# A change to a kernel

A Trainium2 kernel in Tile for eight cores. Each change is traced through the code before it is run; then its result is given, and at the end why.

## The inputs

From the reference program:

~~~python
D_MODEL = 1024
BATCH = 1
SEQ = 2048
DEPTH = 1
CHUNK = 64
N_HEADS_TOTAL = 16
HEAD_DIM = D_MODEL // N_HEADS_TOTAL
N_HEADS_A = 4
LEFT_CHUNKS = 8
BAND = (LEFT_CHUNKS + 1) * CHUNK
MAX_REL = 128
N_HEADS_B = 4
Q_BLOCK = 128
N_HEADS_C = 8
DECAY_LORA = D_MODEL // 16
AAA_LORA = D_MODEL // 16
GATE_LORA = D_MODEL // 8
WIDTH_A = N_HEADS_A * HEAD_DIM
WIDTH_B = N_HEADS_B * HEAD_DIM
WIDTH_C = N_HEADS_C * HEAD_DIM
MIX_WIDTH = WIDTH_A + WIDTH_B + WIDTH_C
COLS_A = 3 * WIDTH_A
COLS_B = 3 * WIDTH_B + N_HEADS_B
COLS_C = 3 * WIDTH_C + DECAY_LORA + AAA_LORA + GATE_LORA
IN_COLS = COLS_A + COLS_B + COLS_C
C_SPLITS = [int(s) for s in np.cumsum([WIDTH_C, WIDTH_C, WIDTH_C, DECAY_LORA, AAA_LORA])]
D_FF = ((8 * D_MODEL // 3 + 127) // 128) * 128
CONV_W = 3
RMS_EPS = 1e-6
LNX_EPS = 64e-5
NEG_INF = -1e30
kernel_name = "hybrid_chunked_fox_rwkv7_convglu"
_drawn_inputs = setup_float32
def setup_float32(seed: int = 0) -> dict:
    key = jax.random.key(0)
    ks = iter(jax.random.split(key, 32))
    nrm = lambda shape, s: jax.random.normal(next(ks), shape, jnp.float32) * s
    L = DEPTH
    return {
        "x": jax.random.normal(next(ks), (BATCH, SEQ, D_MODEL), jnp.float32),
        "mix_norm_g": 1.0 + nrm((L, D_MODEL), 0.02),
        "w_in": nrm((L, D_MODEL, IN_COLS), D_MODEL ** -0.5),
        "q_norm_a": 1.0 + nrm((L, HEAD_DIM), 0.02),
        "k_norm_a": 1.0 + nrm((L, HEAD_DIM), 0.02),
        "rel_bias": nrm((L, N_HEADS_A, 2 * MAX_REL + 1), 0.5),
        "q_norm_b": 1.0 + nrm((L, HEAD_DIM), 0.02),
        "k_norm_b": 1.0 + nrm((L, HEAD_DIM), 0.02),
        "forget_bias": 3.0 + nrm((L, N_HEADS_B), 0.5),
        "shift_mu": jax.random.uniform(next(ks), (L, COLS_C), jnp.float32),
        "w0": -2.0 + nrm((L, WIDTH_C), 0.5),
        "w2": nrm((L, DECAY_LORA, WIDTH_C), 0.5 * DECAY_LORA ** -0.5),
        "a0": nrm((L, WIDTH_C), 0.1),
        "a2": nrm((L, AAA_LORA, WIDTH_C), AAA_LORA ** -0.5),
        "g2": nrm((L, GATE_LORA, WIDTH_C), GATE_LORA ** -0.5),
        "k_k": 0.85 + nrm((L, N_HEADS_C, HEAD_DIM), 0.05),
        "k_a": 1.0 + nrm((L, N_HEADS_C, HEAD_DIM), 0.05),
        "r_k": nrm((L, N_HEADS_C, HEAD_DIM), 0.1),
        "lnx_g": 1.0 + nrm((L, WIDTH_C), 0.02),
        "lnx_b": nrm((L, WIDTH_C), 0.02),
        "w_out": nrm((L, MIX_WIDTH, D_MODEL), MIX_WIDTH ** -0.5),
        "ffn_norm_g": 1.0 + nrm((L, D_MODEL), 0.02),
        "w_up": nrm((L, D_MODEL, 2 * D_FF), D_MODEL ** -0.5),
        "conv_w": nrm((L, CONV_W, D_FF), CONV_W ** -0.5),
        "conv_b": nrm((L, D_FF), 0.02),
        "w_down": nrm((L, D_FF, D_MODEL), D_FF ** -0.5),
    }
def setup_float32(seed=0):
    import zlib
    import numpy as np
    out = dict(_drawn_inputs(seed))
    spreads = {}
    factors = {'mix_norm_g': 3.333,
     'q_norm_a': 8.0,
     'k_norm_a': 8.0,
     'rel_bias': 3.243,
     'q_norm_b': 8.0,
     'k_norm_b': 8.0,
     'w2': 2.832,
     'a0': 3.545,
     'k_k': 7.831,
     'lnx_g': 8.0,
     'lnx_b': 7.6,
     'ffn_norm_g': 3.843,
     'conv_b': 5.876}
    for name, (base, spread) in spreads.items():
        noise = np.random.default_rng([zlib.crc32(name.encode()), seed]).standard_normal(out[name].shape)
        drawn = base * np.exp(spread * noise) if base else spread * noise
        out[name] = __import__('jax').numpy.asarray(drawn.astype(out[name].dtype))
    for name, factor in factors.items():
        out[name] = (out[name] * factor).astype(out[name].dtype)
    return out
def setup_inputs():
    return {k: jnp.asarray(v).astype(jnp.bfloat16) for k, v in setup_float32(0).items()}
~~~

## The kernel

This version passes the check below. Parts that the changes do not touch are left out, as marked.

~~~python
from concourse import mybir
import concourse.bass as bass
from concourse.masks import make_identity
AF = mybir.ActivationFunctionType
OP = mybir.AluOpType
AX = mybir.AxisListType
bf = mybir.dt.bfloat16
f32 = mybir.dt.float32
NEG = -1e30
GROUPS = [list(range(8))]
EIGHT = ("core_a", "core_b", "hbm")
FOUR = ("core_a", "core_b")
def input_shard_spec():
    return {
        "rel_bias": (None, FOUR, None),
        "forget_bias": (None, FOUR),
        "w0": (None, EIGHT),
        "w2": (None, None, EIGHT),
        "a0": (None, EIGHT),
        "a2": (None, None, EIGHT),
        "g2": (None, None, EIGHT),
        "k_k": (None, EIGHT, None),
# ... lines 23 to 27 left out
def kernel(tc, ins, outs):
    nc = tc.nc
    T = 2048
    DC = 1024
# ... lines 32 to 34 left out
    def mm(out, l, r, start=True, stop=True):
        nc.tensor.matmul(out, l, r, start=start, stop=stop)
# ... lines 37 to 43 left out
    ps = est.enter_context(tc.psum_pool(name="ps", bufs=1))
    dr = est.enter_context(tc.tile_pool(name="dr", bufs=1, space=bass.MemoryType.DRAM))
    ACT = mybir.EngineType.Activation
    NOSYNC = mybir.DependencyInfo(mybir.DependencyClass.NoSync, mybir.DependencyReason.DATA)
    turn = [0]
    TAGB = {"r": 3, "s": 3, "o": 2}
    def pst(tag=None, dt=f32):
        if tag is None:
            tag = "rsorsors"[turn[0] % 8]
            turn[0] += 1
        return ps.tile([128, 512 if dt == f32 else 1024], dt, tag=tag, name="pst" + tag, bufs=TAGB[tag])
    def at(off, shape, dt, name, bufs=1):
        return big.tile(shape, dt, name=name, tag=name, offset=off, bufs=bufs)
    NF = 22
    FF = 2816
# ... lines 59 to 70 left out
    rr = at(R2 + 16384, [128, 1025], bf, "rr")
    wv = w_in.rearrange("(k p) c -> p k c", p=128)
    vrows = cst.tile([11, 128], bf, name="vrows")
    vrows2 = cst.tile([96, 128], bf, name="vrows2")
    grow = cst.tile([8, 128], bf, name="grow")
    lo, hi = slice(0, 64), slice(64, 128)
    def wload(eng, W, dst, width, src):
        eng.dma_start(out=W[:, :, dst:dst + width], in_=wv[:, :, src])
    def xload(h):
        for kt in range(8):
            nc.sync.dma_start(out=xT[:, kt, 16 + 1024 * h:16 + 1024 * h + 1024],
                              in_=x_d[1024 * h:1024 * h + 1024, 128 * kt:128 * kt + 128], transpose=True)
    CB = 1540
    v2 = lambda src: src.unsqueeze(0)
    SP = mybir.EngineType.SP
# ... lines 86 to 97 left out
    DVE = mybir.EngineType.DVE
    PE = mybir.EngineType.PE
    POOL = mybir.EngineType.Pool
# ... lines 101 to 112 left out
    ident = cst.tile([128, 128], bf, name="ident")
# ... lines 114 to 121 left out
    w2s = cst.tile([128, 64], bf, name="w2s")
    gd(out=w2s[0:64, :], in_=ins["w2"][0])
    gd(out=w2s[64:128, :], in_=ins["a2"][0])
    omr = cst.tile([128, 64], bf, name="omr")
    fb = cst.tile([128, 1], bf, name="fb")
    fbf = cst.tile([128, 1], f32, name="fbf")
    rows = cst.tile([128, 3, 64], bf, name="rows")
    g2s = cst.tile([128, 64], bf, name="g2s")
    tabr = at(RD + 12416, [1, 768], bf, "tabr")
    ext = dr.tile([1, 768], bf, name="ext")
    lev = {}
    def level_masks(ns):
      for n in ns:
          m = cst.tile([128, 128], bf, name=f"lev{n}")
          h = n // 2
          nc.gpsimd.memset(m[:], 0.0)
          v = m[:].rearrange("p (a b) -> p a b", b=n)
          nc.gpsimd.memset(v[:, :, 0:h], 1.0)
          nc.gpsimd.affine_select(out=v, in_=v, compare_op=OP.is_ge, fill=0.0, base=-h, pattern=[[-n, 128 // n], [0, n]], channel_multiplier=1)
          nc.gpsimd.affine_select(out=v, in_=v, compare_op=OP.is_ge, fill=0.0, base=n - 1, pattern=[[n, 128 // n], [0, n]], channel_multiplier=-1)
          nc.gpsimd.tensor_tensor(m[:], m[:], ident[:], op=OP.add)
          lev[n] = m
    nc.vector.memset(xT[:, :, 0:16], 0.0)
    ones = cst.tile([128, 128], bf, name="ones")
    nc.vector.memset(ones[:], 1.0)
    onef = cst.tile([128, 128], f32, name="onef")
    nc.vector.memset(onef[:], 1.0)
    epsb = cst.tile([128, 4], f32, name="epsb")
    nc.vector.memset(epsb[:, 0:1], 64e-5)
    nc.vector.memset(epsb[:, 1:2], 1e-6)
    blk = cst.tile([128, 128], bf, name="blk")
# ... lines 153 to 155 left out
    vf = cst.tile([128, 115], f32, name="vf")
    vo = cst.tile([128, 16], f32, name="vo")
    rkv = cst.tile([128, 2], bf, name="rkv")
    nc.vector.memset(rkv[:], 0.0)
    def fold(W, act=False):
        for kt in range(8):
            if act:
                nc.scalar.activation(W[:, kt, :], W[:, kt, :], AF.Copy, scale=vf[:, kt:kt + 1])
            else:
                nc.vector.tensor_scalar(W[:, kt, :], W[:, kt, :], vf[:, kt:kt + 1], None, op0=OP.mult)
    rTs = [cst.tile([128, 4], f32, name=f"rT{i}") for i in range(4)]
# ... lines 167 to 176 left out
    XO, PO, DO = RX + 22592, RX + 26688, RX + 29760
    vt = at(RX + 30592, [128, 16, 64], bf, "vt")
    rs = at(RX + 32640, [128, 1024], bf, "rs")
    ks = at(RX + 34688, [128, 1024], bf, "ks")
    rk = at(RX + 36736, [128, 1024], bf, "rk")
    was = at(RD + 14336, [128, T], bf, "was")
    fz = cst.tile([128, 16], f32, name="fz")
    xres = cst.tile([128, 8, 258], bf, name="xres")
    def proj(out, W, c0, rhs_of):
        for kt in range(8):
            mm(out, W[:, kt, c0:c0 + 128], rhs_of(kt), start=(kt == 0), stop=(kt == 7))
    def shift(dst, src, mcol, n0, n1):
        nc.vector.tensor_scalar(dst[:, n0:n1], src[:, 1 + n0:1 + n1], vo[:, mcol - 8:mcol - 7], None, op0=OP.mult)
        nc.vector.scalar_tensor_tensor(dst[:, n0:n1], src[:, n0:n1], vf[:, mcol:mcol + 1], dst[:, n0:n1], op0=OP.mult, op1=OP.add)
    def evac_rk(tb, prk):
        c0 = 512 * tb
        rb = rinv[:, 1 + c0:513 + c0]
        hf, o = tb // 2, (tb % 2) * 512
        nc.vector.tensor_tensor(kr[64 * hf:64 * hf + 64, 1 + o:513 + o], prk[64:128, :], rb[64:128, :], op=OP.mult)
        nc.vector.tensor_tensor(rr[64 * hf:64 * hf + 64, 1 + o:513 + o], prk[0:64, :], rb[0:64, :], op=OP.mult)
        if tb == 1:
            nc.vector.tensor_copy(kr[64:128, 0:1], kr[0:64, 1024:1025])
            nc.vector.tensor_copy(rr[64:128, 0:1], rr[0:64, 1024:1025])
    def rinv_of(tb, pp):
        c0 = 512 * tb
        nc.scalar.activation(rinv[:, 1 + c0:513 + c0], pp[:], AF.Ln, scale=1.0 / 1024, bias=epsb[:, 1:2])
        nc.scalar.activation(rinv[:, 1 + c0:513 + c0], rinv[:, 1 + c0:513 + c0], AF.Exp, scale=-0.5)
    def epsm_of(tb, pp):
        nc.vector.tensor_scalar(epsm[:, 512 * tb:512 * tb + 512], pp[:], 1e-6 / 1024, 1e-12, op0=OP.mult, op1=OP.add)
    def rT_of(tb):
        c0 = 512 * tb
        pr = pst("o")
        for j in range(4):
            mm(pr[:, j:j + 1], rinv[0:1, 1 + c0 + 128 * j:129 + c0 + 128 * j], onef[0:1, 0:1], start=(j == 0), stop=(j == 3))
        nc.vector.tensor_copy(rTs[tb][:], pr[:, 0:4])
    def values(tt):
        pv = pst("s")
        for kt in range(8):
            mm(pv[:, 0:193], xT[:, kt, 16 + 128 * tt:144 + 128 * tt], Wv[:, kt, :], start=(kt == 0), stop=(kt == 7))
        sc = rTs[tt // 4][:, tt % 4:tt % 4 + 1]
        nc.scalar.activation(vt[:, tt, :], pv[:, 0:64], AF.Copy, scale=sc)
        nc.scalar.activation(vAB[:, tt, :, 0:64], pv[:, 64:192].rearrange("p (a b) -> p a b", b=64), AF.Copy, scale=sc)
        nc.scalar.activation(fz[:, tt:tt + 1], pv[:, 192:193], AF.Copy, scale=sc)
    def squares(h, dve):
        xq = at(R2, [128, 8, 1024], bf, "xq")
        for kt in range(8):
            xs = xT[:, kt, 16 + 1024 * h:1040 + 1024 * h]
            if kt in dve:
                nc.vector.tensor_tensor(xq[:, kt, :], xs, xs, op=OP.mult)
            else:
                nc.scalar.activation(xq[:, kt, :], xs, AF.Square)
        return xq
    def ss_mm(pp, xq, kt, i):
        mm(pp[:], ones[:], xq[:, kt, 512 * i:512 * i + 512], start=(kt == 0), stop=(kt == 7))
    def rk_mm(pp, kt, tb):
        mm(pp[:], Wrk[:, kt, :], xT[:, kt, 16 + 512 * tb:528 + 512 * tb], start=(kt == 0), stop=(kt == 7))
    def lora_mm():
        pw = [pst("s"), pst("s")]
        for i in range(2):
            proj(pw[i][:, 0:257], Wl, 128 * i, lambda kt: xT[:, kt, bass.ds(pid * 256 + 15, 257)])
        return pw
    def lora(pw):
        ro = rinv[:, bass.ds(pid * 256, 257)]
        for i in range(2):
            nc.vector.tensor_tensor(lown[:, i, :], pw[i][:, 0:257], ro, op=OP.mult)
            nc.vector.tensor_scalar(lsh[:, i, :], lown[:, i, 1:257], vo[:, 7 + i:8 + i], None, op0=OP.mult)
            nc.vector.scalar_tensor_tensor(lsh[:, i, :], lown[:, i, 0:256], vf[:, 15 + i:16 + i], lsh[:, i, :], op0=OP.mult, op1=OP.add)
            if i == 0:
                nc.scalar.activation(lsh[0:64, 0, :], lsh[0:64, 0, :], AF.Tanh)
            else:
                nc.scalar.activation(lsh[:, 1, :], lsh[:, 1, :], AF.Sigmoid)
    def share():
        dst = [t_[:].rearrange("p (r c) -> p r c", r=8) for t_ in (was, gls)]
        with tc.collective(replica_groups=GROUPS, shared_outs=dst, sems=2) as cc:
            n_ = [cc.remote_dma_broadcast_einops(dst[i], lsh[:, i, :], remote_sem=cc.sems[i], repeat="R p c -> S p R c") for i in range(2)]
            for i in range(2):
                cc.wait_inc(cc.sems[i], n_[i], acquire=[dst[i]])
    ld = at(RD + 18432, [128, 8, 129], f32, "ld")
    av = at(RD + 22560, [128, 8, 128], bf, "av")
    def gates(q):
        pz = pst("r")
        pa_ = pst("r")
        for hf in range(2):
            cc0 = 1024 * hf + 512 * q
            mm(pz[64 * hf:64 * hf + 64, :], w2s[0:64, :], was[0:64, cc0:cc0 + 512])
            mm(pa_[64 * hf:64 * hf + 64, :], w2s[64:128, :], was[64:128, cc0:cc0 + 512])
        nc.scalar.activation(ld[:, 4 * q:4 * q + 4, 1:129], pz[:].rearrange("p (a b) -> p a b", b=128), AF.Sigmoid, bias=vf[:, 10:11])
        nc.scalar.activation(av[:, 4 * q:4 * q + 4, :], pa_[:].rearrange("p (a b) -> p a b", b=128), AF.Sigmoid, bias=vf[:, 11:12])
    def norm_sq(pp):
        sq = at(R2 + 36864, [128, 512], bf, "sq", bufs=2)
        nc.scalar.activation(sq[:], pp[:], AF.Square)
        return sq
    def norm_mm(sq, eps_ap, tag):
        p2 = pst(tag)
        mm(p2[:], blk[:], sq[:], start=True, stop=False)
        if len(eps_ap.shape) == 4:
            eps_ap = eps_ap.rearrange("p i o t -> p i (o t)")
            mm(p2[:].rearrange("p (i t) -> p i t", t=128), blk[:], eps_ap, start=False, stop=True)
        else:
            mm(p2[:], blk[:], eps_ap, start=False, stop=True)
        return p2
    def norm_fa(p2):
        fa = at(R2 + 32768, [128, 512], f32, "fa", bufs=2)
        nc.scalar.activation(fa[:], p2[:], AF.Ln, scale=1.0 / 64)
        nc.scalar.activation(fa[:], fa[:], AF.Exp, scale=-0.5)
        return fa
    def norm_out(pp, fa, gcol, dstA, dstB):
        nc.vector.scalar_tensor_tensor(dstA, pp[0:64, :], vf[0:64, gcol:gcol + 1], fa[0:64, :], op0=OP.mult, op1=OP.mult)
        nc.vector.scalar_tensor_tensor(dstB, pp[64:128, :], vf[64:128, gcol:gcol + 1], fa[64:128, :], op0=OP.mult, op1=OP.mult)
    def k_mm(tb, tag="r"):
        pk = pst(tag)
        proj(pk[:], Wk, 0, lambda kt: xT[:, kt, 16 + 512 * tb:528 + 512 * tb])
        return pk
    def k_eps(tb):
        return epsm[:, 512 * tb:512 * tb + 512]
    def q_eps(j):
        return epsm[:].rearrange("p (i two t) -> p i two t", two=2, t=128)[:, 4 * j:4 * j + 4, bass.ds(par, 1), :]
    def k_out(tb, pk, fa):
        norm_out(pk, fa, 17, kA[0:64, 512 * tb:512 * tb + 512], kB[0:64, 512 * tb:512 * tb + 512])
    def q_mm(j):
        pq = pst("s")
        own = xT[:, :, 16:16 + T].rearrange("p k (i two t) -> p k i two t", two=2, t=128)
        for kt in range(8):
            mm(pq[:].rearrange("p (i t) -> p i t", t=128), Wq[:, kt, :],
               own[:, kt, 4 * j:4 * j + 4, bass.ds(par, 1), :].rearrange("p i o t -> p i (o t)"), start=(kt == 0), stop=(kt == 7))
        return pq
    def q_out(j, pq, fa):
        norm_out(pq, fa, 18, qA[0:64, 512 * j:512 * j + 512], qB[0:64, 512 * j:512 * j + 512])
    m0 = at(RD + 24640, [128, 4, 129], f32, "m0")
    cl = at(RD + 26720, [128, 8, 129], f32, "cl")
    E5 = float(-0.6065306597126334)
    cm = cst.tile([128, 8], f32, name="cm")
    P = at(RD + 30848, [128, 8, 129], bf, "P")
    Pi = at(RD + 32928, [128, 8, 128], bf, "Pi")
    kq = at(RD + 34976, [128, 1024], bf, "kq")
    ksq = at(RD + 37024, [128, 1024], bf, "ksq")
    k2 = at(RD + 39072, [128, 1024], bf, "k2")
    AR = at(RD, [128, 8, 2, 128], bf, "AR")
    Bt = at(RD + 4096, [128, 8, 128], bf, "Bt")
    Kt = at(RD + 6144, [128, 8, 128], bf, "Kt")
    V = at(RD + 8192, [128, 16, 64], bf, "V")
    Sp = at(RD + 10240, [64, 17, 64], bf, "Sp")
    Vc = at(RX + 38784, [128, 16, 64], bf, "Vc")
    vm = cst.tile([128, 16], f32, name="vm")
    bon = cst.tile([128, 16], f32, name="bon")
    vs1 = at(R2 + 28672, [128, 16, 64], bf, "vs1")
    vs2 = at(R2 + 30720, [128, 16, 64], bf, "vs2")
    def vmix(q):
        sl = slice(8 * q, 8 * q + 8)
        nc.gpsimd.tensor_tensor(vs1[:, sl, :], vt[:, sl, :], omr[:].unsqueeze(1).to_broadcast([128, 8, 64]), op=OP.mult)
        nc.gpsimd.tensor_tensor(vs2[:, sl, :], vt[:, sl, :], rows[:, 0:1, :].to_broadcast([128, 8, 64]), op=OP.mult)
    def vshift(q):
        vq = V[:, 8 * q:8 * q + 8, :]
        sl = slice(8 * q, 8 * q + 8)
        pv = pst("s")
        sl = slice(8 * q, 8 * q + 8)
        fl = lambda t_: t_.rearrange("p a b -> p (a b)")
        mm(pv[:], ident[:], fl(vs1[:, sl, :]), start=True, stop=False)
        mm(pv[:], shm[:], fl(vs2[:, sl, :]), start=False, stop=False)
        f0 = 64 if q == 0 else 0
        mm(pv[:, f0:], shb[:], fl(vs2[:, 8 * q - (q > 0):8 * q + 7, :]), start=False, stop=True)
        nc.scalar.activation(vq, pv[:].rearrange("p (a b) -> p a b", b=64), AF.Copy)
        m_ = vm[:, 8 * q:8 * q + 8]
        nc.vector.reduce_sum(m_, vq, axis=AX.X)
        nc.vector.tensor_scalar(m_, m_, 1.0 / 64, None, op0=OP.mult)
        nc.gpsimd.tensor_tensor(Vc[:, 8 * q:8 * q + 8, :], vq, m_.unsqueeze(2).to_broadcast([128, 8, 64]), op=OP.subtract)
    v4 = lambda t_, q: t_[:, 512 * q:512 * q + 512].rearrange("p (a b) -> p a b", b=128)
    def prep_decay(q):
        cs = slice(4 * q, 4 * q + 4)
        nc.vector.tensor_tensor_scan(cl[:, cs].rearrange("p a b -> p (a b)"), m0[:].rearrange("p a b -> p (a b)"),
                                     ld[:, cs].rearrange("p a b -> p (a b)"), 0.0, op0=OP.mult, op1=OP.add)
        nc.vector.tensor_copy(cm[:, cs], cl[:, cs, 64])
        nc.vector.tensor_tensor(cl[:, cs], cl[:, cs], cm[:, cs].unsqueeze(2).to_broadcast([128, 4, 129]), op=OP.subtract)
    def decay_exp(q):
        cs = slice(4 * q, 4 * q + 4)
        nc.scalar.activation(P[:, cs], cl[:, cs], AF.Exp, scale=E5)
        nc.scalar.activation(Pi[:, cs], cl[:, cs, 1:129], AF.Exp, scale=-E5)
    def prep(q):
        cs = slice(4 * q, 4 * q + 4)
        f = slice(512 * q, 512 * q + 512)
        rn = rns[q]
        avf = av[:, cs].rearrange("p a b -> p (a b)")
        nc.gpsimd.tensor_scalar(k2[:, f], avf, vf[:, 13:14], vo[:, 5:6], op0=OP.mult, op1=OP.add)
        nc.gpsimd.tensor_tensor(k2[:, f], k2[:, f], ks[:, f], op=OP.mult)
        nc.vector.tensor_tensor(AR[:, cs, 1, :], v4(rs, q), P[:, cs, 1:129], op=OP.mult)
        nc.vector.scalar_tensor_tensor(kq[:, f], kq[:, f], float(2.0 ** 10), rn[:], op0=OP.mult, op1=OP.mult)
        nc.vector.tensor_tensor(ksq[:, f], kq[:, f], avf, op=OP.mult)
        nc.vector.tensor_tensor(Bt[:, cs], v4(ksq, q), Pi[:, cs], op=OP.mult)
        nc.vector.tensor_tensor(AR[:, cs, 0, :], v4(kq, q), P[:, cs, 0:128], op=OP.mult)
        nc.vector.tensor_tensor(Kt[:, cs], v4(k2, q), Pi[:, cs], op=OP.mult)
    def prep_late(q):
        cs = slice(4 * q, 4 * q + 4)
        f = slice(512 * q, 512 * q + 512)
        db = Dl[:, cs].unsqueeze(2).to_broadcast([128, 4, 128])
        nc.gpsimd.tensor_tensor(Bt2[:, cs], Bt[:, cs], db, op=OP.mult)
        nc.gpsimd.tensor_tensor(Kt2[:, cs], Kt[:, cs], db, op=OP.mult)
        nc.gpsimd.tensor_tensor(rk[:, f], rs[:, f], k2[:, f], op=OP.mult)
    nc.vector.memset(kA[64:128, :], -1.0)
    nc.vector.memset(kB[64:128, :], -1.0)
    pgv = pst("o", bf)
    nc.tensor.transpose(pgv[:, 0:8], grow[:], ident[0:8, 0:8])
    nc.vector.tensor_copy(vf[:, 0:8], pgv[:, 0:8])
    fold(Wrk)
    xq = squares(0, (0, 2, 4, 6, 7))
    fold(Wk)
# ... lines 382 to 384 left out
    for kt in range(8):
        for i in range(2):
            ss_mm(ss[i], xq, kt, i)
        for i in range(2):
            rk_mm(prk[i], kt, i)
    pk = [None] * 4
    rinv_of(0, ss[0])
    epsm_of(0, ss[0])
# ... lines 393 to 396 left out
    nc.tensor.transpose(pgv[:, 0:11], vrows[:], ident[0:11, 0:11])
    nc.vector.tensor_copy(vf[:, 8:19], pgv[:, 0:11])
    nc.vector.tensor_scalar(vo[:, 0:9], vf[:, 8:17], -1.0, 1.0, op0=OP.mult, op1=OP.add)
    nc.vector.tensor_scalar(vf[:, 18:19], vf[:, 18:19], 0.125, None, op0=OP.mult)
    nc.vector.tensor_copy(rkv[0:64, 0:1], vf[0:64, 14:15])
    nc.vector.tensor_copy(rkv[64:128, 1:2], vf[64:128, 14:15])
    pk[0] = k_mm(0)
    evac_rk(0, prk[0])
    rT_of(0)
    pk[1] = k_mm(1)
    evac_rk(1, prk[1])
    rT_of(1)
    fa0 = norm_mm(norm_sq(pk[0]), k_eps(0), "r")
    xq = squares(1, (0, 2, 4, 6, 7))
    values(0)
    values(1)
    fa1 = norm_mm(norm_sq(pk[1]), k_eps(1), "r")
    k_out(0, pk[0], norm_fa(fa0))
    values(2)
    k_out(1, pk[1], norm_fa(fa1))
    values(3)
    nc.gpsimd.memset(ld[:, :, 0:1], 0.0)
    nc.gpsimd.memset(vAB[:, :, :, 64:65], 1.0)
# ... lines 420 to 432 left out
    shm = cst.tile([128, 128], bf, name="shm")
    nc.gpsimd.memset(shm[:], 0.0)
    nc.gpsimd.affine_select(out=shm[:], in_=shm[:], compare_op=OP.not_equal, fill=1.0, base=-1, pattern=[[1, 128]], channel_multiplier=-1)
    shb = cst.tile([128, 128], bf, name="shb")
    nc.gpsimd.memset(shb[:], 0.0)
    nc.gpsimd.affine_select(out=shb[:, 0:1], in_=shb[:, 0:1], compare_op=OP.not_equal, fill=1.0, base=-127, pattern=[[0, 1]], channel_multiplier=1)
    lmask = cst.tile([128, 4, 128], bf, name="lmask")
# ... lines 440 to 444 left out
    m2T = cst.tile([128, 128], bf, name="m2T")
# ... lines 446 to 449 left out
    triu = cst.tile([128, 128], f32, name="triu")
    nc.gpsimd.affine_select(out=triu[:], in_=onef[:], compare_op=OP.is_ge, fill=0.0, base=0, pattern=[[1, 128]], channel_multiplier=-1)
    identf = cst.tile([128, 128], f32, name="identf")
    make_identity(nc, identf[:])
    level_masks((4, 8, 16))
    flip = cst.tile([128, 128], bf, name="flip")
    nc.gpsimd.memset(flip[:], 0.0)
    nc.gpsimd.affine_select(out=flip[:], in_=flip[:], compare_op=OP.not_equal, fill=1.0, base=-127, pattern=[[1, 128]], channel_multiplier=1)
    cwide = cst.tile([128, 384], bf, name="cwide")
    nc.gpsimd.memset(cwide[:], 0.0)
    nc.gpsimd.affine_select(out=cwide[:], in_=cwide[:], compare_op=OP.is_ge, fill=NEG, base=128, pattern=[[-1, 384]], channel_multiplier=1)
    maskB = cst.tile([128, 256], bf, name="maskB")
    nc.gpsimd.tensor_copy(maskB[:], cwide[:, bass.ds(par * (-128) + 128, 256)])
    nc.gpsimd.tensor_copy(fbf[:], fb[:])
    nc.gpsimd.tensor_scalar(omr[:], rows[:, 0, :], -1.0, 1.0, op0=OP.mult, op1=OP.add)
    nc.gpsimd.tensor_copy(tabr[:, 0:511], tabr[:, 511:512].to_broadcast([1, 511]))
    gd(out=ext[:], in_=tabr[:])
# ... lines 467 to 490 left out
    for tt in range(4, 7):
        values(tt)
    pk[2] = k_mm(2, "o")
    for q in range(2):
        f = slice(512 * q, 512 * q + 512)
        shift(ks, kr, 9, 512 * q, 512 * q + 512)
        nc.vector.tensor_scalar(kq[:, f], ks[:, f], vf[:, 12:13], None, op0=OP.mult)
        nc.vector.tensor_tensor(ksq[:, f], kq[:, f], kq[:, f], op=OP.mult)
    values(7)
    sq2 = norm_sq(pk[2])
    pk[3] = k_mm(3, "o")
    sq3 = norm_sq(pk[3])
    vmix(0)
    gates(0)
    gates(1)
    rns = []
    for q in range(2):
        pn = pst("r")
        mm(pn[:], blk[:], ksq[:, 512 * q:512 * q + 512])
        rn = at(R2 + 20480, [128, 512], f32, "rn", bufs=2)
        nc.vector.tensor_scalar(rn[:], pn[:], 1e-24, float(2.0 ** 20), op0=OP.max, op1=OP.mult)
        rns.append(rn)
    values(8)
    for n0 in (0, 512):
        shift(rs, rr, 8, n0, n0 + 512)
    values(9)
    back = nc.scalar.preload_act_table_set("natural_log_exp_and_others")
    prep_decay(0)
    prep_decay(1)
    values(10)
    values(11)
    for q in range(2):
        nc.scalar.activation(rns[q][:], rns[q][:], AF.Ln)
        nc.scalar.activation(rns[q][:], rns[q][:], AF.Exp, scale=-0.5)
        decay_exp(q)
    values(12)
    values(13)
    values(14)
    values(15)
    p2 = norm_mm(sq2, k_eps(2), "r")
    p3 = norm_mm(sq3, k_eps(3), "r")
    fk2 = norm_fa(p2)
    fk3 = norm_fa(p3)
    pq0 = q_mm(0)
    pq1 = q_mm(1)
    pool_region.close()
    Dl = cst.tile([128, 8], f32, name="Dl")
    D = cst.tile([64, 16], f32, name="D")
    Bt2 = at(RD + 22656, [128, 8, 128], bf, "Bt2")
    Kt2 = at(RD + 24704, [128, 8, 128], bf, "Kt2")
    def scales():
        nc.vector.tensor_tensor(Dl[:, 0:7], cl[:, 0:7, 128], cm[:, 1:8], op=OP.add)
        nc.vector.memset(Dl[:, 7:8], 0.0)
        cmx = cst.tile([64, 1], f32, name="cmx")
        nc.vector.tensor_copy(cmx[:], cm[64:128, 0:1])
        nc.vector.tensor_tensor(Dl[0:64, 7:8], cl[0:64, 7, 128:129], cmx[:], op=OP.add)
        nc.scalar.activation(Dl[:], Dl[:], AF.Exp, scale=E5)
        nc.vector.tensor_copy(D[:, 0:8], Dl[0:64, :])
        nc.vector.tensor_copy(D[:, 8:16], Dl[64:128, :])
    Atok = at(RD + 12416, [128, 16, 2, 64], bf, "Atok")
# ... lines 551 to 554 left out
    LM = at(R2, [128, 16, 4, 128], bf, "LM")
    TT = at(R2 + 16384, [128, 16, 128], bf, "TT")
    TN = at(R2 + 20480, [128, 16, 128], bf, "TN")
    AU = at(R2 + 24576, [128, 16, 2, 64], bf, "AU")
# ... lines 559 to 565 left out
    qof = lambda grp: (grp % 2, grp // 2)
    def tok(q, k_):
        src, dst, sgn = ((lambda c_: AR[:, c_, 0, :], Atok[:, :, 0, :], 1.0), (lambda c_: Bt2[:, c_, :], Bneg[:], -1.0),
                         (lambda c_: Kt2[:, c_, :], Ktok[:], 1.0))[k_]
        pb = pst("r", bf)
        for i in range(4):
            nc.tensor.transpose(pb[:, 128 * i:128 * i + 128], src(4 * q + i), ident[:])
        pv4 = pb[:, 0:512].rearrange("p (c h k) -> p h c k", h=2, k=64)
        for hf in range(2):
            nc.scalar.activation(dst[:, 8 * hf + 4 * q:8 * hf + 4 * q + 4], pv4[:, hf], AF.Copy, scale=sgn)
    def lm_mm(grp):
        cs = [4 * grp + i for i in range(4)]
        sl = slice(4 * grp, 4 * grp + 4)
        for j in cs:
            hs = slice(64 * (j // 8), 64 * (j // 8) + 64)
            c_ = j % 8
            pl = pst("r")
            ar = AR[hs, c_, :, :].rearrange("p a b -> p (a b)")
            mm(pl[:, 0:256], Bt[hs, c_, :], ar)
            mm(pl[:, 256:512], Kt[hs, c_, :], ar)
            lmj = LM[:, j].rearrange("p a b -> p (a b)")
            if j % 2 == 0:
                nc.vector.tensor_tensor(lmj, pl[:], lmask[:].rearrange("p a b -> p (a b)"), op=OP.mult)
            else:
                nc.scalar.activation(lmj[:, 0:256], pl[:, 0:256], AF.Copy, scale=-1.0)
                nc.scalar.activation(lmj[:, 256:512], pl[:, 256:512], AF.Copy)
                l4 = lmj.rearrange("p (a b t) -> p a b t", b=2, t=128)
                nc.gpsimd.affine_select(out=l4, in_=l4, compare_op=OP.is_ge, fill=0.0, base=-1, pattern=[[0, 2], [1, 2], [1, 128]], channel_multiplier=-1)
    def lm_fin(grp):
        cs = [4 * grp + i for i in range(4)]
        sl = slice(4 * grp, 4 * grp + 4)
        sel = nc.gpsimd.affine_select(out=LM[:, sl, 0, :], in_=LM[:, sl, 0, :], compare_op=OP.not_equal, fill=1.0, base=0, pattern=[[0, 4], [1, 128]],
                                channel_multiplier=-1)
        nc.vector.tensor_tensor(TT[:, sl], LM[:, sl, 0, :], b4(m2T), op=OP.mult)
        pb = pst("r", bf)
        for i, j in enumerate(cs):
            nc.tensor.transpose(pb[:, 128 * i:128 * i + 128], TT[:, j, :], ident[:])
        nc.scalar.activation(TN[:, sl].rearrange("p a b -> p (a b)"), pb[:, 0:512], AF.Copy)
        return sel
    def level_x(n, grp):
        px = pst("r")
        for i in range(4):
            j = 4 * grp + i
            mm(px[:, 128 * i:128 * i + 128], LM[:, j, 0, :], TN[:, j, :])
        X = at(XO, [128, 4, 128], bf, "X", bufs=4)
        nc.vector.tensor_tensor(X[:], p4(px), b4(lev[n]), op=OP.mult)
        return X
# ... lines 613 to 627 left out
    def mv(grp):
        cs = [4 * grp + i for i in range(4)]
        sl = slice(4 * grp, 4 * grp + 4)
        pm = pst("r")
        for i, j in enumerate(cs):
            mm(pm[:, 64 * i:64 * i + 64], LM[:, j, 2, :], Vc[:, j, :])
        nc.scalar.activation(Atok[:, sl, 1, :], pm[:, 0:256].rearrange("p (a b) -> p a b", b=64), AF.Copy)
    def fin1(grp):
        cs = [4 * grp + i for i in range(4)]
        sl = slice(4 * grp, 4 * grp + 4)
        pa_ = pst("r")
        for i, j in enumerate(cs):
            mm(pa_[:, 128 * i:128 * i + 128], TT[:, j, :], Atok[:, j].rearrange("p a b -> p (a b)"))
        nc.scalar.activation(AU[:, sl].rearrange("p a b c -> p a (b c)"), p4(pa_), AF.Copy)
    def fin2(grp):
        cs = [4 * grp + i for i in range(4)]
# ... lines 644 to 659 left out
    def pair(grp):
        pc = pst("r")
        for p in range(2):
            j = 4 * grp + 2 * p
            mm(pc[0:64, 64 * p:64 * p + 64], Na[:, 2 * grp + p, :], Gt[:, j + 1, :])
        for p in range(2):
            j = 4 * grp + 2 * p
            mm(pc[0:64, 128 + 64 * p:192 + 64 * p], Gt[:, j + 1, :], Hh[:, j, :])
        nc.scalar.activation(Gc[:, 2 * grp:2 * grp + 2].rearrange("p a b -> p (a b)"), pc[0:64, 0:128], AF.Copy)
        nc.vector.tensor_tensor(Hc[:, 2 * grp:2 * grp + 2], pc[0:64, 128:256].rearrange("p (a b) -> p a b", b=64),
                                Hh[:, 4 * grp:4 * grp + 4].rearrange("p (a two) b -> p a two b", two=2)[:, :, 1, :], op=OP.add)
    def fin3(grp):
        cs = [4 * grp + i for i in range(4)]
        sl = slice(4 * grp, 4 * grp + 4)
        hs = slice(64 * (grp // 2), 64 * (grp // 2) + 64)
        pr = pst("r")
        for i, j in enumerate(cs):
            mm(pr[hs, 128 * i:128 * i + 128], AU[:, j, 0, :], LM[:, j, 1, :])
        nc.vector.tensor_tensor(Rh[:, sl], pr[hs, :].rearrange("p (a b) -> p a b", b=128), AR[hs, 4 * (grp % 2):4 * (grp % 2) + 4, 1, :], op=OP.add)
    t1 = cst.tile([128, 16], f32, name="t1")
    t2 = cst.tile([128, 16], f32, name="t2")
    tot = cst.tile([128, 17], f32, name="tot")
    cr = cst.tile([16, 128], f32, name="cr")
    def forget_a():
        nc.vector.tensor_scalar(fz[:], fz[:], fbf[:, 0:1], None, op0=OP.add)
        nc.vector.tensor_scalar(t1[:], fz[:], -1.0, None, op0=OP.mult)
        nc.vector.tensor_tensor(t1[:], t1[:], fz[:], op=OP.max)
        nc.vector.tensor_scalar(t2[:], fz[:], -1.0, 0.0, op0=OP.mult, op1=OP.max)
        nc.vector.memset(tot[:, 0:1], 0.0)
        nc.scalar.activation(t1[:], t1[:], AF.Exp, scale=-1.0)
        nc.scalar.activation(t1[:], t1[:], AF.Ln, bias=onef[:, 0:1])
    def forget_b():
        nc.vector.tensor_tensor(t1[:], t1[:], t2[:], op=OP.add)
        pc = pst("o")
        mm(pc[:, 0:16], triu[:], t1[:])
        mm(pc[:, 16:32], onef[:], t1[:])
        return pc
    def forget_c(pc):
        nc.vector.tensor_tensor_scan(tot[:, 1:17], onef[:, 0:16], pc[:, 16:32], 0.0, op0=OP.mult, op1=OP.add)
        nc.vector.tensor_tensor(t2[:], pc[:, 0:16], tot[:, 0:16], op=OP.add)
        nc.tensor.transpose(pc[0:16, 128:256], t2[:], identf[:])
    def forget_d(pc):
        nc.vector.tensor_copy(cr[:], pc[0:16, 128:256])
        for i in range(3):
            ch = cst.tile([16, 128], bf, name=f"ch{i}")
            nc.vector.tensor_copy(ch[:], cr[:])
            if i < 2:
                nc.vector.tensor_tensor(cr[:], cr[:], ch[:], op=OP.subtract)
            last_row = nc.gpsimd.dma_start(out=kB[65 + i:66 + i, :].rearrange("o (a b) -> o a b", b=128), in_=ch[:])
        return last_row
    bandr = cst.tile([128, 640], bf, name="bandr")
    e0 = ext[:]
    nc.gpsimd.dma_start(out=bandr[:], in_=bass.AP(e0.tensor, e0.offset, [[1, 128], [1, 640]]))
    band = cst.tile([128, 640], bf, name="band")
    biasA = cst.tile([128, 768], bf, name="biasA")
    def bias_a():
        nc.gpsimd.memset(biasA[:], NEG)
        for c0, c1 in ((0, 512), (512, 640)):
            pf = pst("s")
            mm(pf[:, 0:c1 - c0], flip[:], bandr[:, c0:c1])
            nc.scalar.activation(band[:, c0:c1], pf[:, 0:c1 - c0], AF.Copy)
        nc.gpsimd.memset(band[0:64, 576:640], NEG)
        nc.gpsimd.memset(band[64:128, 0:64], NEG)
        nc.gpsimd.tensor_copy(biasA[:, bass.ds(par * 128, 640)], band[:])
    GG = at(RD + 26752, [128, 16, 64], bf, "GG")
    BB = at(RD + 28800, [128, 16, 64], bf, "BB")
# ... lines 726 to 729 left out
    s2 = cst.tile([128, 16], f32, name="s2")
# ... lines 731 to 735 left out
    def gate_mm(q):
        pg = pst("r")
        for i in range(8):
            j = 8 * q + i
            mm(pg[:, 64 * i:64 * i + 64], gls[:, 128 * j:128 * j + 128], g2s[:])
        nc.scalar.activation(gt[:, 8 * q:8 * q + 8, :].rearrange("p a b -> p (a b)"), pg[:], AF.Copy)
    def bonus():
        pbn = pst("r")
        for c_ in range(8):
            mm(pbn[:, 2 * c_:2 * c_ + 2], rk[:, 128 * c_:128 * c_ + 128], rkv[:])
        nc.vector.tensor_copy(bon[:].rearrange("p (h c) -> p c h", h=2), pbn[:, 0:16].rearrange("p (c h) -> p c h", h=2))
        nc.gpsimd.tensor_tensor(GG[:], gt[:], r16(1), op=OP.mult)
        nc.gpsimd.tensor_tensor(BB[:], V[:], bon[:].unsqueeze(2).to_broadcast([128, 16, 64]), op=OP.mult)
        nc.gpsimd.tensor_tensor(BB[:], BB[:], r16(2), op=OP.add)
        nc.gpsimd.tensor_tensor(BB[:], BB[:], gt[:], op=OP.mult)
# ... lines 751 to 767 left out
    def inner(q):
        pys[q] = pst("r")
        for i in range(8):
            j = 8 * q + i
            o = pys[q][:, 64 * i:64 * i + 64]
            mm(o, LM[:, j, 1, :], AU[:, j, 1, :], start=(i == 0), stop=False)
            mm(o, LM[:, j, 3, :], Vc[:, j, :], start=False, stop=False)
    def state(m):
        pS = pst("r")
        mm(pS[0:64, 0:64], Gc[:, m, :], Sp[:, 2 * m, :])
        nc.vector.tensor_tensor(Sp[:, 2 * m + 2, :], pS[0:64, 0:64], Hc[:, m, :], op=OP.add)
    def outer(q):
        pO = pst("r")
        for i in range(4):
            mm(pO[0:64, 64 * i:64 * i + 64], Gt[:, 8 * q + 2 * i, :], Sp[:, 8 * q + 2 * i, :])
        nc.vector.tensor_tensor(odd(Sp, q)[:, :, 1, :], pO[0:64, 0:256].rearrange("p (a b) -> p a b", b=64), odd(Hh, q)[:, :, 0, :], op=OP.add)
    def finish(q):
        for i in range(8):
            j = 8 * q + i
            mm(pys[q][:, 64 * i:64 * i + 64], Rh[:, j, :], Sp[:, j, :], start=False, stop=(i == 7))
        out_c(q, pys[q])
    def recurrence():
        order = (0, 2, 1, 3)
        steps = [(n, g_) for n in seq for g_ in (order if n < 128 else (0, 1, 2, 3))]
        Xn = level_x(*steps[0])
        for k_, (n, g_) in enumerate(steps):
            Xk = Xn
            if k_ + 1 < len(steps):
                Xn = level_x(*steps[k_ + 1])
            level_u(n, g_, Xk, k_ % 2 == 1)
            yield
            if 6 <= k_ < 12:
                tok((k_ - 6) // 3, (k_ - 6) % 3)
            if k_ in (12, 13):
                gate_mm(k_ - 12)
            if k_ == 14:
                bonus()
            if 15 <= k_ < 19:
                mv(order[k_ - 15])
            if n == 128:
                fin1(g_)
                if g_ > 0:
                    yield
                    fin2(g_ - 1)
                    yield
                if g_ > 1:
                    pair(g_ - 2)
            yield
        fin2(3)
        yield
        pair(2)
        state(0)
        fin3(0)
        yield
        pair(3)
        state(1)
        fin3(1)
        yield
        state(2)
        inner(0)
        yield
        state(3)
        outer(0)
        yield
        fin3(2)
        state(4)
        yield
        finish(0)
        yield
        state(5)
        fin3(3)
        yield
        inner(1)
        state(6)
        yield
        outer(1)
        yield
        finish(1)
        nc.vector.tensor_copy(sendC[:, 1:8, 0:2], sendC[:, 0:7, 256:258])
        yield
    seq = (4, 8, 16, 32, 64, 128)
    prep(0)
    lm_mm(0)
    lm_mm(2)
    prep(1)
    lm_fin(0)
    lm_mm(1)
    lm_fin(2)
    k_out(2, pk[2], fk2)
    lm_mm(3)
    steps = recurrence()
    next(steps)
    lm_fin(1)
    forget_a()
    k_out(3, pk[3], fk3)
    sq0 = norm_sq(pq0)
    next(steps)
    next(steps)
    last = lm_fin(3)
    vmix(1)
    scales()
    fpc = forget_b()
    sq1 = norm_sq(pq1)
    next(steps)
    next(steps)
    p2 = norm_mm(sq0, q_eps(0), "o")
    fa0 = norm_fa(p2)
    forget_c(fpc)
    next(steps)
    vshift(0)
    next(steps)
    q_out(0, pq0, fa0)
    rows_in = forget_d(fpc)
    p2 = norm_mm(sq1, q_eps(1), "o")
    fa1 = norm_fa(p2)
    next(steps)
    next(steps)
    q_out(1, pq1, fa1)
    vshift(1)
    next(steps)
    bias_a()
    pgv = pst("s", bf)
    nc.tensor.transpose(pgv[:, 0:96], vrows2[:], ident[0:96, 0:96])
    nc.vector.tensor_copy(vf[:, 19:115], pgv[:, 0:96])
    next(steps)
    il = contextlib.ExitStack()
    il.enter_context(tc.issue_after(last.ins))
    prep_late(0)
    prep_late(1)
# ... lines 897 to 900 left out
    wo = at(RO, [128, 8, 1024], bf, "wo")
    wod = ins["w_out"][0]
    wl = []
    wl.append(nc.sync.dma_start(out=wo[0:64, 0:4, :], in_=wod[0:256, :].rearrange("(h p) c -> p h c", p=64)))
    wl.append(nc.sync.dma_start(out=wo[64:128, 0:4, :], in_=wod[256:512, :].rearrange("(h p) c -> p h c", p=64)))
    wl.append(nc.sync.dma_start(out=wo[:, 4:8, :], in_=wod[512:1024, :].rearrange("(h p) c -> p h c", p=128)))
    wud = ins["w_up"][0].rearrange("(k p) (g c) -> p k g c", p=128, g=2)
    wu = [at(R1, [128, 8, 2, 1408], bf, "wu0")]
    for s_ in range(2):
        for g_ in range(2):
            wl.append(nc.sync.dma_start(out=wu[0][:, :, g_, 704 * s_:704 * s_ + 704], in_=wud[:, :, g_, 704 * s_:704 * s_ + 704]))
    tc.add_manual_dep(wl[0].ins, rows_in.ins.name, mybir.DependencyInfo(mybir.DependencyClass.Sync, mybir.DependencyReason.DATA), reason="small loads first")
    for a_, b_ in zip(wl[1:], wl[:-1]):
        tc.add_manual_dep(a_.ins, b_.ins.name, NOSYNC, reason="load order")
# ... lines 915 to 917 left out
    def pass1(i, q_t, k_t, blocks, m_ap, m_from):
# ... lines 919 to 922 left out
        for b_ in range(nbank):
# ... lines 924 to 928 left out
            if ms:
                mo = (4 * b_ + ms[0] - m_from) * 128
                mm(pS[:, 128 * ms[0]:w_], ident[:], m_ap[:, mo:mo + w_ - 128 * ms[0]], start=False, stop=True)
            nc.vector.reduce_max(mb[:] if nbank == 1 else mx[:, b_:b_ + 1], pS[:, 0:w_], axis=AX.X)
            if b_ == nbank - 1 and nbank > 1:
                nc.vector.reduce_max(mb[:], mx[:, 0:nbank], axis=AX.X)
            yield mb
    def max_row(i, q_t, mb):
        po = pst("o")
        mm(po[0:1, 128:256], mb[:], ident[:])
        nc.vector.tensor_copy(q_t[64:65, 128 * i:128 * i + 128], po[0:1, 128:256])
        return po
    def pass2(po, i, q_t, k_t, v_t, blocks, m_ap, m_from, ycol):
        nb = len(blocks)
        nbank = (nb + 3) // 4
        held = None
        def weigh(b_, bl, pT):
            for x_, kb in enumerate(bl):
                mm(po[:, 0:65], pT[:, 128 * x_:128 * x_ + 128], vAB[:, kb, v_t, :], start=(b_ == 0 and x_ == 0),
                   stop=(b_ == nbank - 1 and x_ == len(bl) - 1))
        for b_ in range(nbank):
# ... lines 950 to 958 left out
            pT = at(PO, [128, 512], bf, "pT", bufs=3)
            nc.scalar.activation(pT[:, 0:w_], pS[:, 0:w_], AF.Exp)
            if held:
                weigh(*held)
# ... lines 963 to 977 left out
    def attend():
        mbs, pos = {}, {}
        for t_ in range(18):
            a_ = pass1(*jobs[t_][0]) if t_ < 16 else iter(())
            c_ = pass2(pos[t_ - 2], *jobs[t_ - 2][1]) if t_ >= 2 else iter(())
            first = True
            go_a = go_c = True
            while go_a or go_c:
                r_ = next(a_, None)
                go_a = r_ is not None
                if go_a:
                    mbs[t_] = r_
                if first and 1 <= t_ < 17:
                    j_ = jobs[t_ - 1][0]
                    pos[t_ - 1] = max_row(j_[0], j_[1], mbs[t_ - 1])
                first = False
                go_c = next(c_, 0) is None
                yield
    g1, g2 = steps, attend()
    for k_ in range(60):
        next(g1, None)
        for _ in range(2 if k_ >= 40 else 1 if k_ % 3 < 2 else 0):
            next(g2, None)
    for g_ in (g1, g2):
        for _ in g_:
            pass
    pb = pst("s", bf)
    for i in range(8):
        nc.tensor.transpose(pb[:, 128 * i:128 * i + 128], yAB[:, i, :], ident[:])
    nc.vector.tensor_copy(sendAB[:, :, 2:130], pb[:].rearrange("p (a b) -> p a b", b=128))
    nc.vector.tensor_copy(sendAB[:, 1:8, 0:2], sendAB[:, 0:7, 128:130])
    region.close()
    il.close()
    act = at(RX, [128, NF, 256], bf, "act")
    x1 = at(RX + 11264, [128, 8, 258], f32, "x1")
    x1b = at(RX + 19520, [128, 8, 258], bf, "x1b")
    x1q = at(RX + 23648, [128, 8, 258], bf, "x1q")
# ... lines 1015 to 1017 left out
    mC = at(RX + 35040, [128, 4, 258], bf, "mC")
    with tc.collective(replica_groups=GROUPS, shared_outs=[recvAB[:]], sems=1) as cc:
        (rv,) = cc.sems
        n_ = cc.remote_dma_broadcast_einops(recvAB[:], sendAB[:], remote_sem=rv, rearrange="R p S c -> S p R c")
        cc.wait_inc(rv, n_, acquire=[recvAB[:]])
    with tc.collective(replica_groups=GROUPS, shared_outs=[recvC[:]], sems=1) as cc:
        (rv,) = cc.sems
        n_ = cc.remote_dma_broadcast_einops(recvC[:], sendC[:], remote_sem=rv, rearrange="R p S c -> S p R c")
# ... lines 1026 to 1030 left out
    rC = recvC[:].rearrange("p (h two) c -> p h two c", two=2)
    nc.vector.tensor_tensor(mC[:], rC[:, :, 0, :], rC[:, :, 1, :], op=OP.add)
    wu.append(at(R2, [128, 8, 2, 1408], bf, "wu1"))
    prev = None
# ... lines 1035 to 1039 left out
    wd = at(RD, [128, NF, 1024], bf, "wd")
    wdd = ins["w_down"][0].rearrange("(k p) c -> p k c", p=128)
    for s_ in range(2):
        dmas.append(nc.sync.dma_start(out=wd[:, 11 * s_:11 * s_ + 11, :], in_=wdd[:, 11 * s_:11 * s_ + 11, :]))
    for a_, b_ in zip(dmas[1:], dmas[:-1]):
        tc.add_manual_dep(a_.ins, b_.ins.name, NOSYNC, reason="load order")
    pos = [pst() for _ in range(8)]
    for c_ in range(8):
        for k_ in range(4):
            mm(pos[c_][:, 0:258], wo[:, k_, 128 * c_:128 * c_ + 128], mAB[:, k_, :], start=(k_ == 0), stop=False)
    for c_ in range(8):
        po = pos[c_]
        for k_ in range(4):
            mm(po[:, 0:258], wo[:, 4 + k_, 128 * c_:128 * c_ + 128], mC[:, k_, :], start=False, stop=(k_ == 3))
        nc.vector.tensor_tensor(x1[:, c_, :], po[:, 0:258], xres[:, c_, :], op=OP.add)
        nc.scalar.activation(h2[:, c_, :], x1[:, c_, :], AF.Copy, scale=vf[:, 19 + c_:20 + c_])
        nc.scalar.activation(x1q[:, c_, :], x1[:, c_, :], AF.Square)
        nc.gpsimd.tensor_copy(x1b[:, c_, :], x1[:, c_, :])
# ... lines 1058 to 1067 left out
        for k_ in range(8):
            mm(pg[:, 0:258], w_[:, k_, 0, fo:fo + 128], h2[:, k_, :], start=(k_ == 0), stop=(k_ == 7))
        pv = pst()
        for k_ in range(8):
# ... lines 1072 to 1103 left out
~~~

## The check

Each version is built for the chip and then run in the instruction-level simulator with its race detector on. The run must end, and the outputs must be finite and agree with the reference within bounds. A version can fail by a data race, a semaphore race, a deadlock, NaN or inf, wrong values, a read of memory that it has not written, or a refusal by the build. The simulator fills memory that was never written with NaN and refuses most reads of bytes that still belong to an earlier tile. Tile gives a tile its slot at its first write; tiles of one tag take their slots in the order in which the code first writes them, while other ready work may be reordered; a deadlock over slots is found when the kernel is built.

## Change 1, to the kernel above

~~~diff
--- before.py
+++ after.py
@@ -293,8 +293,8 @@
         return epsm[:].rearrange("p (i two t) -> p i two t", two=2, t=128)[:, 4 * j:4 * j + 4, bass.ds(par, 1), :]
     def k_out(tb, pk, fa):
         norm_out(pk, fa, 17, kA[0:64, 512 * tb:512 * tb + 512], kB[0:64, 512 * tb:512 * tb + 512])
-    def q_mm(j):
-        pq = pst("s")
+    def q_mm(j, tag):
+        pq = pst(tag)
         own = xT[:, :, 16:16 + T].rearrange("p k (i two t) -> p k i two t", two=2, t=128)
         for kt in range(8):
             mm(pq[:].rearrange("p (i t) -> p i t", t=128), Wq[:, kt, :],
@@ -351,18 +351,21 @@
         cs = slice(4 * q, 4 * q + 4)
         nc.scalar.activation(P[:, cs], cl[:, cs], AF.Exp, scale=E5)
         nc.scalar.activation(Pi[:, cs], cl[:, cs, 1:129], AF.Exp, scale=-E5)
+    def prep_k2(q):
+        f = slice(512 * q, 512 * q + 512)
+        avf = av[:, 4 * q:4 * q + 4].rearrange("p a b -> p (a b)")
+        nc.gpsimd.tensor_scalar(k2[:, f], avf, vf[:, 13:14], vo[:, 5:6], op0=OP.mult, op1=OP.add)
+        nc.gpsimd.tensor_tensor(k2[:, f], k2[:, f], ks[:, f], op=OP.mult)
     def prep(q):
         cs = slice(4 * q, 4 * q + 4)
         f = slice(512 * q, 512 * q + 512)
         rn = rns[q]
         avf = av[:, cs].rearrange("p a b -> p (a b)")
-        nc.gpsimd.tensor_scalar(k2[:, f], avf, vf[:, 13:14], vo[:, 5:6], op0=OP.mult, op1=OP.add)
-        nc.gpsimd.tensor_tensor(k2[:, f], k2[:, f], ks[:, f], op=OP.mult)
-        nc.vector.tensor_tensor(AR[:, cs, 1, :], v4(rs, q), P[:, cs, 1:129], op=OP.mult)
         nc.vector.scalar_tensor_tensor(kq[:, f], kq[:, f], float(2.0 ** 10), rn[:], op0=OP.mult, op1=OP.mult)
         nc.vector.tensor_tensor(ksq[:, f], kq[:, f], avf, op=OP.mult)
         nc.vector.tensor_tensor(Bt[:, cs], v4(ksq, q), Pi[:, cs], op=OP.mult)
         nc.vector.tensor_tensor(AR[:, cs, 0, :], v4(kq, q), P[:, cs, 0:128], op=OP.mult)
+        nc.vector.tensor_tensor(AR[:, cs, 1, :], v4(rs, q), P[:, cs, 1:129], op=OP.mult)
         nc.vector.tensor_tensor(Kt[:, cs], v4(k2, q), Pi[:, cs], op=OP.mult)
     def prep_late(q):
         cs = slice(4 * q, 4 * q + 4)
@@ -510,29 +513,9 @@
         rn = at(R2 + 20480, [128, 512], f32, "rn", bufs=2)
         nc.vector.tensor_scalar(rn[:], pn[:], 1e-24, float(2.0 ** 20), op0=OP.max, op1=OP.mult)
         rns.append(rn)
-    values(8)
-    for n0 in (0, 512):
-        shift(rs, rr, 8, n0, n0 + 512)
-    values(9)
     back = nc.scalar.preload_act_table_set("natural_log_exp_and_others")
-    prep_decay(0)
-    prep_decay(1)
-    values(10)
-    values(11)
-    for q in range(2):
-        nc.scalar.activation(rns[q][:], rns[q][:], AF.Ln)
-        nc.scalar.activation(rns[q][:], rns[q][:], AF.Exp, scale=-0.5)
-        decay_exp(q)
-    values(12)
-    values(13)
-    values(14)
-    values(15)
-    p2 = norm_mm(sq2, k_eps(2), "r")
-    p3 = norm_mm(sq3, k_eps(3), "r")
-    fk2 = norm_fa(p2)
-    fk3 = norm_fa(p3)
-    pq0 = q_mm(0)
-    pq1 = q_mm(1)
+    prep_k2(0)
+    prep_k2(1)
     pool_region.close()
     Dl = cst.tile([128, 8], f32, name="Dl")
     D = cst.tile([64, 16], f32, name="D")
@@ -846,31 +829,56 @@
         nc.vector.tensor_copy(sendC[:, 1:8, 0:2], sendC[:, 0:7, 256:258])
         yield
     seq = (4, 8, 16, 32, 64, 128)
+    def rn_exp(q):
+        nc.scalar.activation(rns[q][:], rns[q][:], AF.Ln)
+        nc.scalar.activation(rns[q][:], rns[q][:], AF.Exp, scale=-0.5)
+        decay_exp(q)
+    prep_decay(0)
+    shift(rs, rr, 8, 0, 512)
+    pq0 = q_mm(0, "s")
+    rn_exp(0)
     prep(0)
+    values(8)
+    values(9)
+    prep_decay(1)
     lm_mm(0)
+    shift(rs, rr, 8, 512, 1024)
+    rn_exp(1)
     lm_mm(2)
+    values(10)
+    p2 = norm_mm(sq2, k_eps(2), "r")
+    lm_fin(0)
     prep(1)
-    lm_fin(0)
+    fk2 = norm_fa(p2)
+    values(11)
+    p3 = norm_mm(sq3, k_eps(3), "r")
+    lm_fin(2)
+    fk3 = norm_fa(p3)
+    k_out(2, pk[2], fk2)
     lm_mm(1)
-    lm_fin(2)
-    k_out(2, pk[2], fk2)
+    values(12)
+    k_out(3, pk[3], fk3)
     lm_mm(3)
+    values(13)
+    pq1 = q_mm(1, "o")
     steps = recurrence()
     next(steps)
+    values(14)
+    values(15)
     lm_fin(1)
     forget_a()
-    k_out(3, pk[3], fk3)
     sq0 = norm_sq(pq0)
     next(steps)
     next(steps)
     last = lm_fin(3)
-    vmix(1)
+    with tc.issue_after(last.ins):
+        vmix(1)
     scales()
     fpc = forget_b()
     sq1 = norm_sq(pq1)
     next(steps)
     next(steps)
-    p2 = norm_mm(sq0, q_eps(0), "o")
+    p2 = norm_mm(sq0, q_eps(0), "s")
     fa0 = norm_fa(p2)
     forget_c(fpc)
     next(steps)
@@ -878,7 +886,7 @@
     next(steps)
     q_out(0, pq0, fa0)
     rows_in = forget_d(fpc)
-    p2 = norm_mm(sq1, q_eps(1), "o")
+    p2 = norm_mm(sq1, q_eps(1), "s")
     fa1 = norm_fa(p2)
     next(steps)
     next(steps)
@@ -996,7 +1004,7 @@
     g1, g2 = steps, attend()
     for k_ in range(60):
         next(g1, None)
-        for _ in range(2 if k_ >= 40 else 1 if k_ % 3 < 2 else 0):
+        for _ in range(2 if k_ >= 40 else 1 if k_ % 8 < 7 else 0):
             next(g2, None)
     for g_ in (g1, g2):
         for _ in g_:
~~~

### Trace

1. Hunks, in order.
   - `q_mm(j, tag)`: the PSUM tag of `pq` becomes a parameter.
   - `prep_k2` takes the two Pool operations on `k2` out of `prep`. The `AR[:, cs, 1, :]` product moves after the `AR[:, cs, 0, :]` product.
   - The block from `values(8)` to `pq1 = q_mm(1)` goes. `prep_k2(0)` and `prep_k2(1)` come before `pool_region.close()`.
   - After `seq`: `rn_exp` is new, and values, decay, norms, `q_mm`, `lm_mm`, `lm_fin` and `k_out` are interleaved. `pq0` takes "s", `pq1` takes "o", both q norms take "s", and `vmix(1)` is wrapped in `issue_after(last.ins)`.
   - The attend pacing changes from `k_ % 3 < 2` to `k_ % 8 < 7`.

2. `prep_k2(q)` reads `av`, `vf[:, 13:14]`, `vo[:, 5:6]` and `ks`. `gates(0)` and `gates(1)` write `av` earlier. `vf[:, 8:19]` and `vo[:, 0:9]` are written after the `vrows` transpose. `shift(ks, kr, 9, ...)` fills both halves of `ks`. Operands are SBUF on Pool, as before. `Kt` in `prep` and `rk` in `prep_late` read `k2` later in the code. The opening of `pool_region` is left out, so its effect on these two Pool operations is not visible. The values hold.

3. Does `prep(0)` still have its inputs? `prep_decay(0)` writes `cl` 0:4 and `cm`. `rn_exp(0)` writes `rns[0]`, `P` and `Pi` for 0:4. `shift(rs, rr, 8, 0, 512)` writes `rs[:, 0:512]`, which `v4(rs, 0)` reads. `prep(1)` follows `prep_decay(1)`, the second `shift` and `rn_exp(1)`. Every piece is written first. The two `AR` planes are disjoint, so swapping their products is neutral.

4. Do the `lm_mm` calls read only prepared chunks? With `j = 4 * grp + i` and `c_ = j % 8`, group 0 gives j 0 to 3, c_ 0 to 3. Group 2 gives j 8 to 11, again c_ 0 to 3, on partitions 64 to 127. Both need only `prep(0)`. Group 1 (j 4 to 7) and group 3 (j 12 to 15) need c_ 4 to 7. `lm_mm(1)` and `lm_mm(3)` come after `prep(1)`. The order is right.

5. Fixed offsets in R2. `rr` starts at R2+16384 and takes 2050 bytes. `TT` covers R2+16384 to R2+20480. `rn` has two 2048-byte slots from R2+20480, and `TN` covers R2+20480 to R2+24576. The last reader of `rr` is `shift(rs, rr, 8, 512, 1024)`, placed before `lm_fin(0)`, the first writer of `TT`. That pair keeps its order.

6. `TN` is different. `lm_fin(0)` writes it first, and `prep(1)`, now later in the code, still reads `rns[1]`. Is this a slot deadlock? The `TN` activation must wait for the release of `rn`, which follows the `kq` operation of `prep(1)`. That operation needs `kq` and `rns[1]`, whose writer `rn_exp(1)` comes earlier. Nothing in `prep(1)` reads `TN`, `TT` or `LM`, and it takes no PSUM tile. On DVE it may follow the `TT` product of `lm_fin(0)`, which waits for `LM`, `m2T` and `rr`. So the activation waits, `prep(1)` runs as other ready work, `rn` is released, and the activation proceeds. The two tags differ, so first-write order within a tag does not forbid this. There is no cycle.

7. Tag "r", three slots, around that wait: four `pl` of `lm_mm(0)`, four of `lm_mm(2)`, `p2`, `pb` of `lm_fin(0)`, `p3`, `pb` of `lm_fin(2)`, then four of `lm_mm(1)`. Each `pl` leaves through a DVE product or two ACT copies. `p2` leaves by `norm_fa`, whose `fa` slot is freed by `k_out(0)`. `pb` waits for the `TN` write, hence for `prep(1)`, which wants no "r" slot. `p3` leaves by `norm_fa` into the other `fa` slot, freed by `k_out(1)`. `p2` and `p3` each hold one of the three slots, which leaves a slot for the `pb` written before their `norm_fa`.

8. Tag "o", two slots: `pk[2]` and `pk[3]` hold both. `k_out(2)` and `k_out(3)` now both precede `pq1 = q_mm(1, "o")`. `pq1` takes the first freed slot, and `fpc` from `forget_b()` takes the other. `fpc` ends at the copy in `forget_d`, and `pq1` ends at `q_out(1)`. Had the q norms stayed on "o", the first would have waited on these two; they use "s". `max_row` comes later. The body of `level_u` is left out, so its tag is not assumed.

9. Tag "s", three slots: `pq0` holds one from `q_mm(0, "s")` to `q_out(0)`. `values(8)` to `values(15)` turn over the other two, each ended by three ACT copies. Then come the `sq0` norm, `vshift(0)`, the `sq1` norm, `vshift(1)` and two tiles of `bias_a`. Releasing `pq0` needs the `sq0` norm, which needs one of the two turning slots. It gets one, so `pq0` cannot block itself.

10. `sq` and `fa` have two slots each. `sq2` and `sq3` end at their norms, before `sq0` and `sq1` are written. `fk2` and `fk3` end at `k_out(2)` and `k_out(3)`, before the new `fa0` and `fa1`. These rotate cleanly.

11. Late readers. `values(14)` and `values(15)` follow `next(steps)` but precede `forget_a`, so all sixteen columns of `fz` are written before it. `vmix(1)` reads `vt` 8 to 15, all written. Its `issue_after` points back to the Pool select of `lm_fin(3)`, which reads nothing of `vs1` or `vs2`: a backward edge.

12. `Wq`, `Wv` and `xT` are now read after the first writes of `AR`, `Bt`, `Kt`, `LM`, `TT` and `TN`. Their placement is in lines left out. Sharing with `AR` in RD would matter: `lm_mm(0)` needs `AR`, and `pq1` waits for `k_out`, which waits for `p2` behind `lm_mm(0)` in "r". No printed line shows such sharing. `epsm` is safe from the R2 tiles, because the earlier version already read `q_eps` after writing `LM`, `TT` and `TN`. `ld` (RD+18432 to RD+22560) and `cl` (from RD+26720) are clear of `AR`, `Bt` and `Kt`, which end at RD+8192.

13. ACT tables: the Trainium skill's page "ScalarE: Activation LUTs" says that the compiler back end puts a load before every activation that needs one. The moved Ln and Exp in `rn_exp` therefore do not rest on where the preload stands.

14. PSUM banks: the Trainium skill's page "PSUM — Partial Sum Buffer" says that `first_mm` clears a whole 2 KiB bank over the quadrants written. Every `pst` is one bank, so interleaving the `q_mm`, `values` and `lm_mm` groups cannot clear another group's bits.

15. Pacing: for k_ below 40 there are 35 calls of `next(g2)` instead of 27, and both generators are drained afterwards. Within `attend`, the tag order is unchanged. The printed recurrence parts use only "r". `level_u`, `fin2` and `out_c` are not fully printed and are not guessed at.

16. Weighing. Every moved read follows its writer, tags "o" and "s" release without cycles, and the new operands are legal. The riskiest access is the `TN` write over live `rns[1]`; `prep(1)`, which depends on nothing from `lm_fin(0)`, closes it. The unseen placement of `Wq`, `Wv` and `xT` is the remaining doubt. The forecast is a pass.

Verdict before the run: it passes the check (chance of passing: 66 in 100).

### Result

The version passed the check.

## Why change 1 passed

A near version deadlocked:

~~~text
concourse.bass_interp.DeadlockException: Deadlock detected!
Tile psto_1150 (needed by I-1151, InstMatmult from kernel.py::36) is waiting for a slot of tag 'o' of pool 'ps' (bufs=2); all of that tag's slots are held by psto_1008, psto_1126.
If the tiles on a line above must be live at the same time, raise bufs= for their tag or give some of them another tag.
Core 0, ins I-1152, InstMatmult from kernel.py::36 deadlocked waiting for instruction I-1151, InstMatmult from kernel.py::36 to start in instruction I-1152
Core 0, ins I-1154, InstActivation from kernel.py::280 deadlocked waiting for instruction I-1152, InstMatmult from kernel.py::36 to complete in instruction I-1154
[cut]
~~~

From that version to this one:

~~~diff
--- before.py
+++ after.py
@@ -879,5 +879,5 @@
     next(steps)
     next(steps)
-    p2 = norm_mm(sq0, q_eps(0), "o")
+    p2 = norm_mm(sq0, q_eps(0), "s")
     fa0 = norm_fa(p2)
     forget_c(fpc)
@@ -887,5 +887,5 @@
     q_out(0, pq0, fa0)
     rows_in = forget_d(fpc)
-    p2 = norm_mm(sq1, q_eps(1), "o")
+    p2 = norm_mm(sq1, q_eps(1), "s")
     fa1 = norm_fa(p2)
     next(steps)
~~~

The place most likely to break was PSUM tag "o", which `TAGB` gives two slots. `pq1 = q_mm(1, "o")` now holds one until `q_out(1, pq1, fa1)`, and `fpc = forget_b()` holds the other until the copy into `cr` in `forget_d(fpc)`. Both are live when the first q norm is formed, so the line that keeps the order possible is `p2 = norm_mm(sq0, q_eps(0), "s")`.

The near version had "o" there. Its message says that `psto_1150` waits for a slot of tag 'o' with bufs=2, held by `psto_1008` and `psto_1126`; these are likely `pq1` and the `fpc` tile. The blocked activation is at `norm_fa`'s Ln, `nc.scalar.activation(fa[:], p2[:], AF.Ln, scale=1.0 / 64)`, which the listing's line numbers put at line 280. The norm comes before `forget_c` and `forget_d` in the code, and `pq1`'s last reader comes later still. The printed part of the message does not say why `forget_c` and `forget_d`, which do not read that norm, did not run ahead of it.

With "s", `pq0` holds one of three slots and the `values` tiles in the other two end by ACT copies, so a slot comes free. The rule is from the message: tiles live together may not exceed their tag's bufs.

The second norm's "s" is not separately tested; by then `forget_d` stands earlier in the code and frees one "o" slot.

On a chip. No chip run of this version is shown, and a pass in the simulator leaves that open.

The trace in hindsight. The forecast was right. Step 8 decided it: it named `pq1` and `fpc` as the two holders of "o" and said that a q norm left there "would have waited on these two"; the near version's message shows that wait, and step 9 shows the room in "s". Step 1 has a slip: the `back` line inside the block that "goes" stays in place. Step 12 left the placement of `Wq`, `Wv` and `xT` open, and step 2 that of `pool_region`; the pass settles both for the checker, as it does the unprinted `level_u`, `fin2` and `out_c` in steps 8 and 15. Step 6, on `TN` over live `rns[1]`, was called the riskiest access; its chain holds and the run agrees, but the near version failed at step 8's place.

To carry over. When a change moves a long-lived PSUM tile to another tag, list the tiles of that tag live at each later first write up to its last reader, and compare the count with the tag's bufs.
